# A change to a kernel

A Trainium2 kernel in raw Bass. Each change is traced through the code before it is run; then its result is given, and at the end why.

## The inputs

From the reference program:

~~~python
D_MODEL = 1024
BATCH = 1
SEQ = 256
DEPTH = 1
CTX_LEN = 256
GRID_W = 64
GLA_HEADS = 4
GLA_DK = 128
GLA_DV = 256
GLA_RANK = 16
GLA_TAU = 16.0
GLA_CHUNK = 64
GLA_QK = GLA_HEADS * GLA_DK
GLA_V = GLA_HEADS * GLA_DV
RET_HEADS = 4
RET_DK = 128
RET_DV = 256
RET_CHUNK = 128
RET_QK = RET_HEADS * RET_DK
RET_V = RET_HEADS * RET_DV
ROPE_BASE = 10000.0
N_GROUPS = 4
EXPERTS_PER_GROUP = 8
N_EXPERTS = N_GROUPS * EXPERTS_PER_GROUP
TOP_K = 2
EXPERT_FF = 256
MOE_BLOCK = 128
NORM_EPS = 1e-6
IN_SPLITS = (GLA_QK, GLA_QK, GLA_V, GLA_V, GLA_RANK, GLA_RANK,
             RET_QK, RET_QK, RET_V, RET_V, D_MODEL, D_MODEL)
IN_WIDTH = sum(IN_SPLITS)
HEAD_DIM = 64
ROPE_THETA = 10000.0
EPS = 1e-6
ATTN_SCALE = HEAD_DIM ** -0.5
Q_BLOCK = 128
DSA_HEADS = 8
DSA_Q_RANK = 256
DSA_KV_RANK = 128
IDX_HEADS = 8
IDX_DIM = 64
IDX_SCALE = IDX_HEADS ** -0.5 * IDX_DIM ** -0.5
DSA_TOPK_MAX = 256
NSA_HEADS = 8
NSA_KV_HEADS = 2
NSA_GROUP = NSA_HEADS // NSA_KV_HEADS
CMP_BLOCK = 32
def setup_inputs(seed=0):
    out = dict(first_inputs(seed))
    for name, value in second_inputs(seed + 1).items():
        if name != "x":
            out[name + "_2"] = value
    return out
def setup_inputs(seed=0):
    import zlib
    import numpy as np
    out = dict(_drawn_inputs(seed))
    spreads = {}
    factors = {'b_router_group': 8.0,
     'b_router_expert': 2.759,
     'norm1_g_2': 2.772,
     'dsa_cq_g_2': 3.261,
     'dsa_ckv_g_2': 8.0,
     'idx_k_ln_g_2': 3.867,
     'idx_k_ln_b_2': 4.706,
     'dsa_qn_g_2': 8.0,
     'dsa_kn_g_2': 8.0,
     'nsa_cmp_pe_2': 8.0,
     'nsa_qn_g_2': 8.0,
     'nsa_kn_g_2': 8.0,
     'norm2_g_2': 8.0,
     'mem_norm_g_2': 8.0,
     'xq_norm_g_2': 8.0,
     'xk_norm_g_2': 8.0,
     'norm3_g_2': 9.602}
    for name, (base, spread) in spreads.items():
        noise = np.random.default_rng([zlib.crc32(name.encode()), seed]).standard_normal(out[name].shape)
        drawn = base * np.exp(spread * noise) if base else spread * noise
        out[name] = __import__('jax').numpy.asarray(drawn.astype(out[name].dtype))
    for name, factor in factors.items():
        out[name] = (out[name] * factor).astype(out[name].dtype)
    return out
~~~

## The kernel

This version passes the check below. Parts that the changes do not touch are left out, as marked.

~~~python
import numpy as np
import concourse.bass as bass
from concourse import mybir
from contextlib import ExitStack
F32 = mybir.dt.float32
U32 = mybir.dt.uint32
ALU = mybir.AluOpType
ACT = mybir.ActivationFunctionType
AX = mybir.AxisListType
P = 128
L = 256
NT = L // P
D = 1024
KD = D // P
# ... lines 15 to 26 left out
BIG = 1e30
# ... lines 28 to 30 left out
NCMP = 15
# ... lines 32 to 40 left out
def const_layout():
    sizes = [("ident", P), ("perm", P), ("upper", P), ("ones", P), ("lower", P), ("after", P),
             ("before", P), ("decay", HEADS * 2 * L), ("qdec", 2 * HEADS * L), ("kdec", 16),
             ("cosf", L), ("sinf", L), ("cos2", 64), ("sin2", 64), ("nsin2", 64), ("cosc", 32), ("sinc", 32),
             ("causal", 384), ("cmask", 30), ("tie4", 4), ("tie32", 32), ("slots", 64)]
    at, where = 0, {}
# ... lines 47 to 50 left out
def constants():
# ... lines 52 to 54 left out
        at, m = where[name]
# ... lines 56 to 92 left out
    tri = np.where(i[None, :] <= i[:, None], 0.0, -BIG)
    put("causal", np.concatenate([tri, np.zeros((P, P)), tri], 1))
    put("cmask", np.where(end <= s.T[:, :, None], 0.0, -BIG))
# ... lines 96 to 111 left out
    at, where = 0, {}
# ... lines 113 to 118 left out
def plan():
    sums, freed = [], []
    def tile(*names):
        sums.extend(names)
        freed.append(("sum", len(sums)))
# ... lines 124 to 182 left out
    sums.append("kcT")
    tile("pj6")
# ... lines 185 to 201 left out
NO = {name: n for n, name in enumerate(SUMS)}
# ... lines 203 to 212 left out
def program(nc, stream, cdram, coldram, rowdram, biasdram, x, ctxt, cvec, wlr_d, wr_d, mem, wukv_d, out):
# ... lines 214 to 217 left out
    with st:
# ... lines 219 to 259 left out
        def C(name):
            at, n = where[name]
            return consts[:, at:at + n]
# ... lines 263 to 276 left out
        ident, ones = C("ident"), C("ones")
        hl = hTl[:, :].rearrange("p (k t) -> p k t", k=KD)
        hc = hTc[:, :].rearrange("p (k t) -> p k t", k=KD)
        QK, V, ST, FA, LC, LL, CX, SC, GT = 0, 4096, 8192, 12288, 14336, 16384, 18432, 24576, 25600
# ... lines 281 to 325 left out
        first_rows, second_rows = region(LC + 2560, D), C("qdec").rearrange("p (q n) -> p q n", q=2)
# ... lines 327 to 344 left out
        h1T = region(FA, KD, L)
# ... lines 346 to 352 left out
        def RT(q):
            return RTs[q // 8][:, q % 8, :]
# ... lines 355 to 357 left out
        BL = region(6656, 2, 32, NCMP)
        KC, VC = region(7616, 2, HD), region(7744, 2, HD)
        KCD = region(7872, 2, 2, HD)
        kcT = region(8128, 2, 16)
# ... lines 362 to 371 left out
        iacc, ibias = region(21120, 384), region(21504, 384)
# ... lines 373 to 389 left out
        turn_tables = C("decay")[:, 0:1536].rearrange("p (n f i e) -> p n f i e", n=6, f=2, i=NT)
        NSA_Q, DSA_Q, DSA_K, SLC_K, WIN_K, PLAIN = range(6)
        bank = [st.enter_context(nc.psum_tensor(f"bank{k}", [P, 512], F32)) for k in range(8)]
# ... lines 393 to 404 left out
        sum_ready, sum_taken = sem("sum_ready"), sem("sum_taken")
# ... lines 406 to 444 left out
        cs_ready, cs_sub, cs_exp = sem("cs_ready"), sem("cs_sub"), sem("cs_exp")
        s_ready, s_max, probs, pt_ready, pt_taken, av_done = (
            sem("s_ready"), sem("s_max"), sem("probs"), sem("pt_ready"), sem("pt_taken"), sem("av_done"))
# ... lines 448 to 457 left out
        STEPS = 12
# ... lines 459 to 476 left out
        def _(sp):
# ... lines 478 to 494 left out
            for t in range(MOE_AT):
# ... lines 496 to 498 left out
                elif t == 3:
                    sp.dma_start(xr[:, 0:2, :], ctxt.rearrange("b (i p) d -> p (b i) d", p=P)).then_inc(ctx_in, 16)
                    load_ada(1)
                elif t == 5:
# ... lines 503 to 517 left out
            for s in range(RING):
                kind, n = FREED[MOE_AT + s - RING]
                assert kind == "sum"
# ... lines 521 to 557 left out
        def _(pool):
# ... lines 559 to 574 left out
            c2, s2, n2 = (C(name).rearrange("p (i e) -> p i e", i=NT) for name in ("cos2", "sin2", "nsin2"))
# ... lines 576 to 592 left out
            for kv in range(2):
                kv16 = kbT[:, kv, :].rearrange("p (m l) -> p l m", l=16)
                for a in range(2):
                    pool.tensor_tensor(BL[:, kv, 16 * a:16 * a + 16, :], kv16[:, :, a:a + NCMP],
                                       pe_cols[:, kv, 16 * a:16 * a + 16].unsqueeze(2).broadcast_to([P, 16, NCMP]),
                                       ALU.add).then_inc(bl_ready, 1)
        @block.scalar
        def _(act):
# ... lines 601 to 604 left out
            def take(name):
                assert NO[name] == taken.n, (name, SUMS[taken.n])
# ... lines 607 to 773 left out
            for i in range(8):
                if i + 1 < 4:
                    decays(i + 1)
                elif i < 7:
# ... lines 778 to 811 left out
            for name in ("g1a", "g1b", "mod2"):
                b = take(name)
                if name == "mod2":
# ... lines 815 to 820 left out
                    continue
# ... lines 822 to 883 left out
            assert taken.n == MOE_SUMS
# ... lines 885 to 924 left out
            for k in (0, 2):
                act.wait_ge(raw_ready, RAW["pj"][0] + k + 1)
                for n in range(2):
                    ins = act.activation(h1T[:, 2 * k + n, :], bank[(NO["pj0"] + k) % NB][:, 256 * n:256 * n + 256], ACT.Copy,
# ... lines 929 to 986 left out
            def turned_heads(n):
                copy(f"hT{n}", RTs[n // 4][:, 2 * n % 8:2 * n % 8 + 2, :])
            def turned_key(name, q):
                b = take(name)
                act.activation(RT(q), b[:, 0:256], ACT.Copy).then_inc(sum_taken, 1)
# ... lines 992 to 997 left out
            for n in TURNS[:2]:
                turned_heads(n)
# ... lines 1000 to 1014 left out
            for kv, dst in (("ck", KC), ("cv", VC)):
                for g in range(2):
                    b = take(f"{kv}{g}")
                    act.activation(dst[0:NCMP, g, :], b[0:NCMP, 0:HD], ACT.Copy).then_inc(sum_taken, 1)
                    taken.one()
            act.wait_ge(head_ms, 5)
            act.activation(hrt[0:NCMP, 48:50], hms[0:NCMP, 48:50], ACT.Sqrt).then_inc(head_rt, 1)
# ... lines 1022 to 1024 left out
            for n in TURNS[2:5]:
                turned_heads(n)
            heads_root(6, (0, 8))
            preload(ACT.Exp)
            def pair_exps(s):
                act.wait_ge(s_max, s + 1)
                for half in range(2):
                    for i, (a, z) in enumerate(TILES):
                        ins = act.activation(sS[s % 3][:, half, a:z], sS[s % 3][:, half, a:z], ACT.Exp, scale=-1.0,
                                             bias=nmax[:, s % 2, 2 * half + i:2 * half + i + 1],
                                             accum_out=pair_sum[:, s % 2, 2 * half + i:2 * half + i + 1])
                ins.then_inc(probs, 1)
            def pair_turned(m):
                for half in range(2):
                    act.wait_ge(pt_ready, 2 * turn_no(m) + half + 1)
                    if m >= 2:
                        act.wait_ge(av_done, 2 * m - 2)
                    act.activation(pT[m % 2][:, half, :], bank[2 + half][:, 0:384], ACT.Copy).then_inc(pt_taken, 1)
            def compressed_turned(n):
                for c in range(2):
                    act.wait_ge(pt_ready, 2 * (6 + 2 * n) + c + 1)
                    act.activation(PCT[0:NCMP, 8 * n + 4 * c:8 * n + 4 * c + 4, :],
                                   bank[2 + c][0:NCMP, :].rearrange("p (a b) -> p a b", a=4), ACT.Copy).then_inc(pt_taken, 1)
            def out_copied(k):
                act.activation(oT2[:, k:k + 2, :], bank[k // 2 % 2][:, :].rearrange("p (a b) -> p a b", a=2),
                               ACT.Copy).then_inc(o_read, 1)
            pair_exps(0)
            for n in TURNS[5:7]:
                turned_heads(n)
            b = take("kcT")
            act.activation(kcT[:, :, 0:NCMP], b[:, 0:32].rearrange("p (g n) -> p g n", g=2)[:, :, 0:NCMP],
# ... lines 1056 to 1070 stand in the diff
                    act.wait_ge(cs_sub, 1)
                    act.activation(cS, cS, ACT.Exp, scale=-1.0).then_inc(cs_exp, 1)
                if s >= 4:
                    pair_turned(s - 2)
                if s in (7, 8):
                    compressed_turned(s - 7)
                if s == 10:
                    act.wait_ge(av_done, 16)
                    out_copied(4)
                    out_copied(6)
            act.wait_ge(av_done, 20)
            out_copied(0)
            act.wait_ge(av_done, 24)
            out_copied(2)
            preload(ACT.Sqrt)
            def chunk_squares(k):
                for i in range(NT):
                    piece_squares(hlat[:, i, 256 * k:256 * k + 256], tm[1][:, 256 * i:256 * i + 256], sp[:, i, k:k + 1])
            folded("ao0", [parts_o], [parts_o[:, 3, :]])
            act.wait_ge(sum_taken, NO["ao0.3"] + 1)
            chunk_squares(0)
            raw_turned("xq", 0, hT3, col("norm2", 0))
            raw_turned("xq", 1, hT3, col("norm2", 2))
            folded("ao1", [parts_o], [parts_o[:, 3, :]])
            chunk_squares(1)
            act.wait_ge(sum_taken, NO["ao1.3"] + 1)
            raw_turned("xq", 2, hT3, col("norm2", 4))
            raw_turned("xq", 3, hT3, col("norm2", 6))
            chunk_squares(2)
            chunk_squares(3)
            act.wait_ge(means, 6)
# ... lines 1102 to 1109 left out
            def query_exps(n):
                act.wait_ge(s_max, STEPS + n + 1)
# ... lines 1112 to 1116 left out
            def query_turned(m):
                act.wait_ge(pt_ready, 2 * STEPS + 4 + m + 1)
                if m >= 2:
                    act.wait_ge(av_done, 2 * STEPS + m - 1)
                act.activation(xPT[m % 2], bank[(NO["xp00"] + 2 + m % 2) % NB][:, :], ACT.Copy).then_inc(pt_taken, 1)
# ... lines 1122 to 1157 left out
            assert taken.n == len(SUMS)
        @block.tensor
        def _(pe):
            t = Count()
            done = Count()
            def tile():
                n = t.n
                pe.wait_ge(tile_loaded[n % RING], 16 * (n // RING + 1))
                t.one()
                return ring[:, n % RING, :].rearrange("p (k n) -> p k n", k=KD)
            def fresh(name):
                n = done.n
                assert NO[name] == n, (name, SUMS[n])
                if n >= NB:
                    pe.wait_ge(sum_taken, n - NB + 1)
                done.one()
                return bank[n % NB]
            def feature_rows(name, w, h):
                b = fresh(name)
# ... lines 1177 to 1181 left out
            def token_rows(name, w, h):
                b = fresh(name)
                for i in range(NT):
                    for k in range(KD):
                        mm = pe.matmul(b[:, 256 * i:256 * i + 256], h[:, k, 128 * i:128 * i + 128], w[:, k, :],
                                       start=(k == 0), stop=(k == KD - 1))
                mm.then_inc(sum_ready, 1)
            def folded(name, w0, w1, acts, features=False):
                at, part, fold = folded_at(name)
                assert at == done.n
# ... lines 1192 to 1227 left out
            def turn(name, src, k):
                turn_into(fresh(name), src, k)
# ... lines 1230 to 1238 left out
            def token_chunk(b, w, h, c):
                for k in (2 * c, 2 * c + 1):
                    for i in range(NT):
                        mm = pe.matmul(b[:, 256 * i:256 * i + 256], h[:, k, 128 * i:128 * i + 128], w[:, k, :],
                                       start=(k == 0 and i == 0), stop=(k == KD - 1), skip_group_check=True)
                return mm
# ... lines 1245 to 1264 left out
            b = fresh("xk0")
            for c in range(4):
                pe.wait_ge((raw_act, raw_dve)[c % 2], c // 2 + 1)
                mm = token_chunk(b, w, mT2, c)
            mm.then_inc(sum_ready, 1)
            token_rows("xk1", tile(), mT2)
# ... lines 1271 to 1292 left out
            token_rows("xv0", tile(), mT2)
# ... lines 1294 to 1303 left out
            token_chunk(bank[7], w, mT2, 0)
            modulation_turned(1)
            for c in range(1, 4):
                mm = token_chunk(bank[7], w, mT2, c)
# ... lines 1308 to 1312 left out
            b = fresh("lr")
# ... lines 1314 to 1339 left out
            after, before = C("after"), C("before")
            for d in range(2):
                for s in range(2):
                    b = fresh(f"e{d}{s}")
# ... lines 1344 to 1354 left out
            for name, kd, v, n in (("sg", kd_g, gvc, 4), ("sr", kd_r, rvc, 8)):
                pe.wait_ge(ctxk_ready, n)
                for h in range(HEADS):
                    b = fresh(f"{name}{h}")
# ... lines 1359 to 1364 left out
            def before_factors(i):
                b = fresh(f"fac{i}")
                if i < HEADS:
                    c = slice(128 * i, 128 * i + 128)
# ... lines 1369 to 1372 left out
                else:
                    mm = pe.matmul(b[:, :], C("perm"), rqk[:, i - HEADS, :, :], start=True, stop=True)
                mm.then_inc(sum_ready, 1)
            before_factors(0)
            token_rows("gate0", tile(), hl)
            for i in range(8):
# ... lines 1379 to 1399 left out
                if i < 7:
                    before_factors(i + 1)
                    token_rows(f"gate{i + 1}", tile(), hl)
# ... lines 1403 to 1405 left out
                for j in range(NT):
                    o = O[i % 2][:, 256 * j:256 * j + 256]
                    c = slice(128 * j, 128 * j + 128)
# ... lines 1409 to 1414 left out
                if i in AD_AT:
                    modulation(fresh(f"ad{AD_AT[i]}"), 0, 1).then_inc(sum_ready, 1)
            folded("mg0", tile(), tile(), [(hl, folds_h)])
            def spread(name, b2, n0):
                b = fresh(name)
# ... lines 1420 to 1431 left out
            for k in range(8):
                b = fresh(f"ot{k}")
# ... lines 1434 to 1445 left out
            b = fresh("rc")
# ... lines 1447 to 1462 left out
            turns = [fresh("yt11"), fresh("yt10")]
            pe.wait_ge(sum_taken, NO["yt00"] + 1)
            begun = []
            for j in range(2):
                begun.append((fresh(f"wo{j}"), tile()))
                for c in range(2):
                    token_chunk(*begun[j], yT, c)
# ... lines 1470 to 1473 left out
            for j in range(4):
                if j < 2:
                    for c in range(2, 4):
                        mm = token_chunk(*begun[j], yT, c)
                    mm.then_inc(sum_ready, 1)
                else:
                    token_rows(f"wo{j}", tile(), yT)
# ... lines 1481 to 1485 left out
            b = fresh("rt")
# ... lines 1487 to 1503 left out
            fresh("rank")
            b = bank[3]
            both = oh.rearrange("p j e -> p (j e)")
            pe.matmul(b[:, 0:64], C("before"), both, start=True, stop=True)
            pe.matmul(b[:, 64:128], ones, both, start=True, stop=True).then_inc(sum_ready, 1)
            assert t.n == MOE_AT and done.n == MOE_SUMS
# ... lines 1510 to 1599 left out
            b = fresh("pj0")
            for c in range(4):
                pe.wait_ge((raw_act, raw_dve)[c % 2], RAW["pj"][1 + c % 2] + c // 2 + 1)
                mm = token_chunk(b, w, h1T, c)
            mm.then_inc(sum_ready, 1)
            for j in range(1, 3):
                token_rows(f"pj{j}", tile(), h1T)
            pe.wait_ge(cT_ready, 1)
            for name, tiles in (("cT0", (0, 1)), ("cT1", (2,))):
                b = fresh(name)
# ... lines 1610 to 1617 left out
            def low_rank(name, q):
                for j in range(NT):
                    b = fresh(f"{name}{j}")
# ... lines 1621 to 1625 left out
            b = fresh("kvd")
# ... lines 1627 to 1630 left out
            token_rows("pj3", tile(), h1T)
            b = fresh("kb")
# ... lines 1633 to 1637 left out
            def turn_heads(n):
                b = fresh(f"hT{n}")
# ... lines 1640 to 1645 left out
            def pair_of_scores(at, qpair, kpair, ready):
                for i, (a, z) in enumerate(TILES):
                    for half in range(2):
                        r = slice(64 * half, 64 * half + 64)
                        mm = pe.matmul(bank[at + half][:, a:z], RT(qpair)[r, 128 * i:128 * i + 128],
                                       RT(kpair)[r, 0:z - a], start=True, stop=True)
# ... lines 1652 to 1657 left out
            def turn_key(name, q):
                b = fresh(name)
# ... lines 1660 to 1670 left out
            token_rows("pj4", tile(), h1T)
            pe.wait_ge(bl_ready, 4)
            for kv, name in enumerate(("ck", "cv")):
                tile()
                w = ring[:, (t.n - 1) % RING, :].rearrange("p (l e) -> p l e", l=32)
                bs = [fresh(f"{name}{g}") for g in range(2)]
                for l in range(32):
                    for g in range(2):
                        r = slice(64 * g, 64 * g + 64)
                        mm = pe.matmul(bs[g][0:NCMP, 0:HD], BL[r, kv, l, :], w[r, l, :], start=(l == 0), stop=(l == 31))
                        if l == 31:
                            mm.then_inc(sum_ready, 1)
            token_rows("pj5", tile(), h1T)
# ... lines 1684 to 1690 left out
            def pair_scores(s):
                q, k, _ = pair_step(s)
                pair_of_scores(4 + 2 * (s % 2), q, k, s_ready)
            def pair_turn(m):
                pe.wait_ge(pair_norm, m + 1)
                for half in range(2):
                    n = 2 * turn_no(m) + half
                    if n >= 2:
                        pe.wait_ge(pt_taken, n - 1)
                    for c in range(3):
                        mm = pe.transpose(bank[2 + half][:, 128 * c:128 * c + 128], sS[m % 3][:, half, 128 * c:128 * c + 128], ident)
                    mm.then_inc(pt_ready, 1)
            def pair_values(m):
                v = pair_step(m)[2]
                p = (m // 2 if m < H2 else m - H2)
                b = bank[p // 2]
                at = 256 * (p % 2)
                if m in (8, 10):
                    pe.wait_ge(o_read, (m - 6) // 2)
                pe.wait_ge(pt_taken, 2 * turn_no(m) + 2)
                for k in range(2):
                    for half in range(2):
                        mm = pe.matmul(b[64 * half:64 * half + 64, at + 128 * k:at + 256], v(k),
                                       pT[m % 2][:, half, 256 * k:256 * k + 256 - 128 * k],
                                       start=(m in (0, 4, 8, 10) and k == 0), stop=(k == 1 and m >= H2), skip_group_check=True)
                        if k == 1:
                            mm.then_inc(av_done, 1)
            def compressed_turn(n):
                cS5 = cS.rearrange("p (a i h n) -> p a i h n", a=2, i=NT, h=4)
                pe.wait_ge(cs_norm, 1)
                for c in range(2):
                    pe.wait_ge(pt_taken, 2 * (6 + 2 * n) + c - 1)
                    for m in range(4):
                        h, j = divmod(8 * n + 4 * c + m, 2)
                        mm = pe.transpose(bank[2 + c][0:NCMP, 128 * m:128 * m + 128], cS5[:, h % 2, j, h // 2, 0:NCMP], ident)
                    mm.then_inc(pt_ready, 1)
            pe.wait_ge(idx_relu, 6)
            pair_scores(0)
            pe.wait_ge(idx_relu, 8)
            pair_scores(1)
            for n in TURNS[5:7]:
                turn_heads(n)
            pe.wait_ge(kc_ready, 1)
            b = fresh("kcT")
            for g in range(2):
# ... lines 1736 to 1777 stand in the diff
                            h = 2 * p + half
                            pe.matmul(bank[p // 2][64 * half:64 * half + 64, 256 * (p % 2):256 * (p % 2) + 256],
                                      VC[0:NCMP, p // 2, :], PCT[0:NCMP, 2 * h:2 * h + 2, :],
                                      start=False, stop=False, skip_group_check=True)
            pe.wait_ge(o_read, 4)
            folded("ao0", tile(), tile(), [(oT2, folds_o)])
            pe.wait_ge(sum_taken, NO["ao0.3"] + 1)
            for k in range(2):
                turn_raw(k, bank[4 + 2 * k], bank[5 + 2 * k])
            folded("ao1", tile(), tile(), [(oT2, folds_o)])
            w = tile()
            b = fresh("xq0")
            for c in range(4):
                if c == 2:
                    pe.wait_ge(sum_taken, NO["ao1.3"] + 1)
                    for k in range(2):
                        turn_raw(2 + k, bank[4 + 2 * k], bank[5 + 2 * k])
                raw_turned("xq", c)
                mm = token_chunk(b, w, hT3, c)
            mm.then_inc(sum_ready, 1)
            w = tile()
            at = NO["xq1"]
            pe.wait_ge(sum_taken, at - NB + 1)
            b = bank[at % NB]
            for c in range(4):
                if c == 2:
                    pe.wait_ge(sum_taken, NO["xq0"] + 1)
                    turn("xqT0", qx, 0)
                    assert done.n == at
                    done.one()
                mm = token_chunk(b, w, hT3, c)
# ... lines 1809 to 1822 left out
            for n in range(XH + 1):
                if n < XH:
                    pe.wait_ge(pair_norm, STEPS + n + 1)
                    if n >= 2:
                        pe.wait_ge(pt_taken, 2 * STEPS + 4 + n - 1)
# ... lines 1828 to 1833 left out
                if m >= 0:
                    if m >= 2:
                        pe.wait_ge(ox_ready, m - 1)
                    pe.wait_ge(pt_taken, 2 * STEPS + 4 + m + 1)
# ... lines 1838 to 1842 left out
            for j in range(2):
                tile()
                w = ring[:, (t.n - 1) % RING, :].rearrange("p (k n) -> p k n", k=4)
                for i in range(NT):
                    b = fresh(f"xp{j}{i}")
# ... lines 1848 to 1857 left out
            b = fresh("ff0")
# ... lines 1859 to 1915 left out
            assert done.n == len(SUMS) and t.n == len(FREED)
        @block.vector
        def _(dve):
            step = Count()
            def W(ins):
                ins.then_inc(dve_step, 1)
                dve.wait_ge(dve_step, step.one())
# ... lines 1923 to 2077 left out
            kdec = C("kdec").rearrange("p (d s h) -> p d s h", d=2, s=2)
# ... lines 2079 to 2105 left out
            def ret_factors(i):
                h = i - HEADS
                f = fac[i % 2]
                qdec = C("qdec").rearrange("p (d h t) -> p d h t", d=2, h=HEADS)
                cs = C("cosf").unsqueeze(1).broadcast_to([P, 2, L])
                sn = C("sinf").unsqueeze(1).broadcast_to([P, 2, L])
# ... lines 2112 to 2124 left out
            def decayed(i):
# ... lines 2126 to 2128 left out
                dve.tensor_tensor(scT[i % 2], X[:, :], C("decay")[:, 512 * h:512 * h + 512], ALU.mult).then_inc(scores_taken, 1)
            for i in range(8):
                if i < HEADS:
# ... lines 2132 to 2137 left out
                    up = C("upper").bitcast(U32)
# ... lines 2139 to 2141 left out
                elif i < 7:
# ... lines 2143 to 2145 left out
                elif i < 7:
# ... lines 2147 to 2201 left out
            def branch_added(p, n):
                c = slice(256 * n, 256 * n + 256)
# ... lines 2204 to 2280 left out
            S(dve.tensor_tensor(sel, sel, C("tie4").unsqueeze(1).broadcast_to([P, NT, 4]), ALU.mult))
# ... lines 2282 to 2286 left out
            S(dve.tensor_scalar(sel, sel, -1.0, BIG, ALU.add, ALU.mult))
# ... lines 2288 to 2294 left out
            def first_max(oh, vmax):
# ... lines 2296 to 2299 left out
                S(dve.tensor_tensor(oh, oh, C("tie32").unsqueeze(1).broadcast_to([P, NT, 32]), ALU.mult))
# ... lines 2301 to 2306 left out
            S(dve.scalar_tensor_tensor(e1, oh1, -1e38, e1, ALU.mult, ALU.add))
# ... lines 2308 to 2329 left out
            def overflow():
                dve.tensor_reduce(r2[11][:, 0:1], rank[:, 1, :, :].rearrange("p j e -> p (j e)"), AX.X, ALU.max).then_inc(sum_taken, 1)
                dve.wait_ge(sum_taken, NO["rank"] + 1)
                dve.tensor_scalar(over_i[:, :], r2[11][:, 0:1], float(CT), None, ALU.is_gt).then_inc(over_ready, 1)
            slots = C("slots")[:, 0:CT].unsqueeze(1).broadcast_to([P, 8, CT])
            def experts(R, r, first):
# ... lines 2336 to 2355 left out
                for n in range(PAIRS):
# ... lines 2357 to 2373 left out
                    for m in range(2):
                        dve.wait_ge(R.y_ready, r * (2 * PAIRS) + (2 * n + m + 1 + 2 * R.ahead))
                        c = slice(512 * m, 512 * m + 512)
                        for g in range(2):
                            own = slice(64 * g, 64 * g + 64)
# ... lines 2379 to 2392 left out
            for k in (1, 3):
                dve.wait_ge(raw_ready, RAW["pj"][0] + k + 1)
                for n in range(2):
                    ins = dve.tensor_scalar(h1T[:, 2 * k + n, :], bank[(NO["pj0"] + k) % NB][:, 256 * n:256 * n + 256],
# ... lines 2397 to 2474 left out
            dve.tensor_scalar(hms[:, 40:42], hms[:, 40:42], 1.0 / HD, EPS, ALU.mult, ALU.add).then_inc(head_ms, 1)
            dve.wait_ge(idx_q_ready, 1)
            T(turn_heads(R[:, :, 0:8, :], R2[:, :, 0:8, :], DSA_Q, 8))
            dve.wait_ge(head_rt, 3)
            T(dve.reciprocal(hms[:, 40:42], hrt[:, 40:42]))
            T(dve.reciprocal(hms[:, 16:32], hrt[:, 16:32]))
            settle()
            kd = R[:, :, 16, :]
            T(dve.tensor_scalar(hms[:, 16:32], hms[:, 16:32], -HD ** -0.5, None, ALU.mult))
            W(dve.tensor_tensor(kd, kd, hms[:, 40:42].unsqueeze(2).broadcast_to([P, NT, HD]), ALU.mult))
            T(turn_one(kd, R2[:, :, 26, :], DSA_K))
            turn_copy(27).then_inc(heads_ready, 1)
            def idx_added(h):
                dve.wait_ge(idx_relu, h + 1)
                for i, (a, z) in enumerate(TILES):
                    w = wsc[:, i, h:h + 1]
                    if h == 0:
                        ins = dve.tensor_scalar(iacc[:, a:z], rel[0][:, a:z], w, None, ALU.mult)
                    else:
                        ins = dve.scalar_tensor_tensor(iacc[:, a:z], rel[h % 4][:, a:z], w, iacc[:, a:z], ALU.mult, ALU.add)
                    if i == 0:
                        T(ins)
                    else:
# ... lines 2498 to 2503 stand in the diff
                    T(dve.max(top8[:, 8 * i:8 * i + 8], iacc[:, a:z]))
                settle()
# ... lines 2506 to 2514 stand in the diff
            for _ in range(3):
                top_round()
            dve.wait_ge(head_sq, 3)
            W(dve.tensor_reduce(hms[:, 32:40], hsq[:, 0:512].rearrange("p (n e) -> p n e", e=HD), AX.X, ALU.add))
            dve.tensor_scalar(hms[:, 32:40], hms[:, 32:40], 1.0 / HD, EPS, ALU.mult, ALU.add).then_inc(head_ms, 1)
            dve.wait_ge(head_rt, 4)
            W(dve.reciprocal(hms[:, 32:40], hrt[:, 32:40]))
            for i in range(NT):
                T(dve.tensor_tensor(kh[:, i, :, :, :],
                                    p2[:, i, KV0 + 256:KV0 + 768].rearrange("p (r v e) -> p r v e", r=2, e=HD)[:, :, 0:2, :],
                                    hms[:, 32 + 4 * i:36 + 4 * i].rearrange("p (r g) -> p r g", r=2).unsqueeze(3).broadcast_to([P, 2, 2, HD]),
                                    ALU.mult))
            settle()
            dve.wait_ge(heads_ready, 2)
            for i in range(NT):
                a, b = (v[:, 256 * i:256 * i + 256].rearrange("p (r g e) -> p r g e", r=2, g=2) for v in (ta, tb))
                gc, gs = (turn_tables[:, SLC_K:WIN_K + 1, f, i, :].unsqueeze(2).broadcast_to([P, 2, 2, HD]) for f in range(2))
                T(dve.tensor_tensor(a, kh[:, i, :, :, :], gc, ALU.mult))
                T(dve.tensor_tensor(b[:, :, :, 0:32], kh[:, i, :, :, 32:64], gs[:, :, :, 0:32], ALU.mult))
                T(dve.tensor_tensor(b[:, :, :, 32:64], kh[:, i, :, :, 0:32], gs[:, :, :, 32:64], ALU.mult))
            settle()
            a, b = (v[:, 0:512].rearrange("p (i n) -> p i n", i=NT) for v in (ta, tb))
            a, b = (v.rearrange("p i (n e) -> p i n e", n=4) for v in (a, b))
# ... lines 2538 to 2544 left out
                a = t1[0:parts, 0:32 * nh].rearrange("p (h e) -> p h e", e=32)
                b = t2[0:parts, 0:32 * nh].rearrange("p (h e) -> p h e", e=32)
                cb = cos[0:parts].unsqueeze(1).broadcast_to([parts, nh, 32])
                sb_ = sin[0:parts].unsqueeze(1).broadcast_to([parts, nh, 32])
                x1, x2 = src[:, :, 0:32], src[:, :, 32:64]
                for half, (u, v, op) in enumerate(((x1, x2, ALU.subtract), (x2, x1, ALU.add))):
                    T(dve.tensor_tensor(a, u, cb, ALU.mult))
                    W(dve.tensor_tensor(b, v, sb_, ALU.mult))
                    for dst in dsts:
                        T(dve.tensor_tensor(dst[:, :, 32 * half:32 * half + 32], a, b, op))
                    settle()
            def compressed_keys():
                dve.wait_ge(sum_taken, NO["cv1"] + 1)
                W(dve.tensor_tensor(kr[0:NCMP], KC[0:NCMP], KC[0:NCMP], ALU.mult))
                W(dve.tensor_reduce(hms[0:NCMP, 48:50], kr[0:NCMP], AX.X, ALU.add))
                dve.tensor_scalar(hms[0:NCMP, 48:50], hms[0:NCMP, 48:50], 1.0 / HD, EPS, ALU.mult, ALU.add).then_inc(head_ms, 1)
                dve.wait_ge(head_rt, 5)
                W(dve.reciprocal(hms[0:NCMP, 48:50], hrt[0:NCMP, 48:50]))
                W(dve.tensor_tensor(KC[0:NCMP], KC[0:NCMP], hms[0:NCMP, 48:50].unsqueeze(2).broadcast_to([NCMP, 2, HD]), ALU.mult))
                W(dve.tensor_tensor(KC[0:NCMP], KC[0:NCMP],
                                    row("kn_cmp")[0:NCMP].unsqueeze(1).broadcast_to([NCMP, 2, HD]), ALU.mult))
                rotate(KC[0:NCMP], [KCD[0:NCMP, :, 0, :], KCD[0:NCMP, :, 1, :]], C("cosc"), C("sinc"), NCMP, 2)
                dve.memset(ss[:, 3:4], 0.0).then_inc(kc_ready, 1)
            def queries_turned(n):
# ... lines 2569 to 2574 stand in the diff
                dve.tensor_scalar(q, q, 1.0 / HD, EPS, ALU.mult, ALU.add).then_inc(head_ms, 1)
            def queries_root(n):
                q = hms[:, 8 * n:8 * n + 8]
                dve.wait_ge(head_rt, 6 + n)
                W(dve.reciprocal(q, hrt[:, 8 * n:8 * n + 8]))
                W(dve.tensor_scalar(q, q, -HD ** -0.5, None, ALU.mult))
            T(dve.memset(cS, 0.0))
            top_round()
            compressed_keys()
# ... lines 2584 to 2589 stand in the diff
                dve.wait_ge(s_ready, 2 * s + 2)
                if s >= 3:
                    dve.wait_ge(pt_ready, 2 * turn_no(s - 3) + 2)
                mask = C("causal") if s < H2 else ibias
                for half in range(2):
                    h = (2 * (s // 2) if s < H2 else 2 * (s - H2)) + half
                    for i, (a, z) in enumerate(TILES):
                        at = 8 * (h // 4) + 4 * i + h % 4 if s < H2 else 16 + 8 * i + h
                        ins = dve.tensor_tensor_reduce(sS[s % 3][:, half, a:z], bank[4 + 2 * (s % 2) + half][:, a:z], mask[:, a:z],
                                                       hms[:, at:at + 1], 3e38, ALU.add, ALU.min,
                                                       nmax[:, s % 2, 2 * half + i:2 * half + i + 1])
                ins.then_inc(s_max, 1)
            def pair_weighted(m):
                dve.wait_ge(probs, m + 1)
                W(dve.reciprocal(pair_sum[:, m % 2, :], pair_sum[:, m % 2, :]))
                for half in range(2):
                    for i, (a, z) in enumerate(TILES):
                        r = pair_sum[:, m % 2, 2 * half + i:2 * half + i + 1]
                        pr = sS[m % 3][:, half, a:z]
                        if m < H2:
                            h = 2 * (m // 2) + half
                            ins = dve.tensor_scalar(pr, pr, r, gates[:, i, h, 1 + m % 2:2 + m % 2], ALU.mult, ALU.mult)
                        else:
                            ins = dve.tensor_scalar(pr, pr, r, None, ALU.mult)
                ins.then_inc(pair_norm, 1)
            c16 = cS.rearrange("p (g n) -> p g n", n=16)[:, :, 0:NCMP]
            c8 = cS.rearrange("p (a i h n) -> p i a h n", a=2, i=NT, h=4)[:, :, :, :, 0:NCMP]
            cm = C("cmask").rearrange("p (i n) -> p i n", i=NT)
            q4 = hms[:, 0:16].rearrange("p (u i b a) -> p a i u b", u=2, i=NT, b=2)
            def compressed_masked():
                dve.wait_ge(cs_ready, 2)
                for par in range(2):
                    for i in range(NT):
                        at = 8 * par + 4 * i
                        T(dve.tensor_tensor(c16[:, at:at + 4, :].rearrange("p (u b) n -> p u b n", u=2),
                                            bank[4 + par][:, 384 + 64 * i:448 + 64 * i].rearrange("p (u b n) -> p u b n", u=2, b=2)[:, :, :, 0:NCMP],
                                            q4[:, par, i, :, :].unsqueeze(3).broadcast_to([P, 2, 2, NCMP]), ALU.mult))
                settle()
                for i in range(NT):
                    T(dve.tensor_tensor(c8[:, i, :, :, :], c8[:, i, :, :, :],
                                        cm[:, i, :].unsqueeze(1).unsqueeze(1).broadcast_to([P, 2, 4, NCMP]), ALU.subtract))
                settle()
                W(dve.tensor_reduce(cmx, c16, AX.X, ALU.min))
                W(dve.tensor_scalar(cmx, cmx, BIG / 10, None, ALU.min))
                dve.tensor_tensor(c16, c16, cmx.unsqueeze(2).broadcast_to([P, 16, NCMP]), ALU.subtract).then_inc(cs_sub, 1)
            def compressed_weighted():
                dve.wait_ge(cs_exp, 1)
                W(dve.tensor_reduce(crs, c16, AX.X, ALU.add))
                W(dve.tensor_scalar(crs, crs, 1e-30, None, ALU.max))
                W(dve.reciprocal(crs, crs))
                dve.wait_ge(gates_ready, 1)
                c4 = crs.rearrange("p (a i h) -> p a i h", a=2, i=NT)
                for par in range(2):
                    T(dve.tensor_tensor(c4[:, par, :, :], c4[:, par, :, :], gates[:, :, par:8:2, 0], ALU.mult))
                settle()
# ... lines 2645 to 2668 stand in the diff
                at, part, fold = folded_at(name)
                rows = lambda i, n: hlat[:, i, 512 * p + 256 * n:512 * p + 256 * n + 256]
                b, q = part_banks(at, 0), parts_o
                weights_fold(name, *ring_tiles(AO_AT + 2 * p))
                dve.wait_ge(sum_taken, at)
                dve.wait_ge(sum_ready, at + 1)
                dve.wait_ge(part_taken, part + 3)
                T(dve.tensor_tensor(rows(0, 0), rows(0, 0), q[:, 3, :], ALU.add))
                T(dve.tensor_tensor(q[:, 1, :], b[0], q[:, 1, :], ALU.subtract))
                T(dve.tensor_tensor(rows(0, 1), rows(0, 1), b[0], ALU.add))
                dve.wait_ge(sum_ready, at + 2)
                T(dve.tensor_tensor(q[:, 2, :], b[1], q[:, 0, :], ALU.add))
                settle()
                dve.tensor_tensor(rows(0, 1), rows(0, 1), q[:, 2, :], ALU.add).then_inc(sum_taken, 1)
                T(dve.tensor_tensor(rows(1, 1), rows(1, 1), q[:, 1, :], ALU.add))
                dve.wait_ge(sum_ready, at + 3)
                T(dve.tensor_tensor(q[:, 0, :], b[2], q[:, 2, :], ALU.add))
                settle()
                T(dve.tensor_tensor(rows(1, 0), rows(1, 0), q[:, 0, :], ALU.add))
                settle()
                dve.tensor_tensor(rows(1, 1), rows(1, 1), q[:, 0, :], ALU.add).then_inc(sum_taken, 2)
                dve.wait_ge(sum_ready, at + 4)
                dve.tensor_tensor(rows(1, 0), rows(1, 0), b[3], ALU.subtract).then_inc(sum_taken, 1)
            dve.wait_ge(o_read, 3)
# ... lines 2693 to 2709 left out
            def query_max(n):
                dve.wait_ge(s_ready, 2 * STEPS + n + 1)
# ... lines 2712 to 2717 left out
            def query_weighted(n):
                dve.wait_ge(probs, STEPS + n + 1)
# ... lines 2720 to 2724 left out
            def out_copied(m):
                dve.wait_ge(av_done, 2 * STEPS + m + 1)
# ... lines 2727 to 2830 left out
def column_tile(w, at, width=TC):
# ... lines 2832 to 2836 left out
def stream_of(a):
# ... lines 2838 to 2842 left out
    for at, n in ((gqa, 2), (gka, 2), (gva, 4), (rka, 2), (rva, 4), (rqa, 2)):
# ... lines 2844 to 2852 left out
        for w, at in ((win, mga), (win, mga + 1024), (a["w_branch_gla"][0], 0), (a["w_branch_ret"][0], 0)):
# ... lines 2854 to 2859 left out
    at = 0
# ... lines 2861 to 2876 left out
    assert len(s) == ADA_AT
# ... lines 2878 to 2917 left out
~~~

## The check

Each version is built for the chip and then run in the instruction-level simulator with its race detector on. The run must end, and the outputs must be finite and agree with the reference within bounds. A version can fail by a data race, a semaphore race, a deadlock, NaN or inf, wrong values, a read of memory that it has not written, or a refusal by the build. The simulator fills memory that was never written with NaN and refuses most reads of bytes that still belong to an earlier tile. The race detector takes semaphore waits and drains, with what follows from them, as order. Queue order serves between TensorE's matmuls and transposes, except in the row-tile case below; on another engine it does not order a compute instruction's write after an earlier compute instruction's read, whatever the distance. It also counts as data races, when nothing orders them, two engines on one PSUM bank and 32-partition quadrant, reads included; two matmuls from different row tiles of one tiling mode into one bank and quadrant; and two Pool instructions in which different Q7 cores both read or both write the same 16 partitions, the cores being counted from each operand's start partition. A wait on an engine's compute instruction covers its earlier compute instructions. Most reads of SBUF or PSUM bytes last written under another tensor's name are refused, padding included.

## Change 1, to the kernel above

~~~diff
--- before.py
+++ after.py
@@ -1056,15 +1056,16 @@
                            ACT.Copy).then_inc(sum_taken, 1)
             taken.one()
             pair_exps(1)
+            pair_exps(2)
+            pair_turned(0)
             project(6)
             query_squares(1)
-            pair_turned(0)
-            turned_heads(3)
-            pair_exps(2)
+            pair_turned(1)
+            pair_exps(3)
             heads_root(7, (8, 16))
             preload(ACT.Exp)
-            pair_turned(1)
-            for s in range(3, STEPS + 2):
+            turned_heads(3)
+            for s in range(4, STEPS + 2):
                 if s < STEPS:
                     pair_exps(s)
                 if s == 4:
@@ -1736,42 +1737,50 @@
                 mm = pe.transpose(b[:, 16 * g:16 * g + NCMP], KCD[0:NCMP, g, :, :].rearrange("p a b -> p (a b)"),
                                   ident[0:NCMP, 0:NCMP])
             mm.then_inc(sum_ready, 1)
-            token_rows("pj6", tile(), h1T)
             pe.wait_ge(s_max, 1)
             pair_scores(2)
-            pe.wait_ge(sum_taken, NO["pj6"] + 1)
+            w = tile()
+            b = fresh("pj6")
+            token_chunk(b, w, h1T, 0)
+            token_chunk(b, w, h1T, 1)
+            pe.wait_ge(sum_taken, NO["kcT"] + 1)
             pair_turn(0)
             pe.wait_ge(s_max, 2)
             pair_scores(3)
+            token_chunk(b, w, h1T, 2)
+            token_chunk(b, w, h1T, 3).then_inc(sum_ready, 1)
+            pair_turn(1)
             pe.wait_ge(heads_ready, 5)
-            pe.wait_ge(pt_taken, 2)
             turn_heads(3)
+            pe.wait_ge(sum_taken, NO["pj6"] + 1)
+            pair_values(0)
             pe.wait_ge(sum_taken, NO["hT3"] + 1)
-            pair_turn(1)
-            pair_values(0)
-            for s in range(4, STEPS + 3):
+            def compressed_scores():
+                for j in range(NT):
+                    for hh in range(4):
+                        for par in range(2):
+                            r = slice(64 * par, 64 * par + 64)
+                            h = 2 * hh + par
+                            at = 384 + 64 * j + 16 * hh
+                            mm = pe.matmul(bank[4 + par][:, at:at + NCMP], RT(4 + h // 2)[r, 128 * j:128 * j + 128],
+                                           kcT[r, h // 4, 0:NCMP], start=True, stop=True)
+                            if (j, hh) == (1, 3):
+                                mm.then_inc(cs_ready, 1)
+            for s in range(4, STEPS + 4):
                 if s < STEPS:
                     pe.wait_ge(s_max, s - 1)
                     if s == 6:
                         pe.wait_ge(cs_sub, 1)
+                    pair_scores(s)
                     if s == 4:
-                        for j in range(NT):
-                            for hh in range(4):
-                                for par in range(2):
-                                    r = slice(64 * par, 64 * par + 64)
-                                    h = 2 * hh + par
-                                    at = 384 + 64 * j + 16 * hh
-                                    mm = pe.matmul(bank[4 + par][:, at:at + NCMP], RT(4 + h // 2)[r, 128 * j:128 * j + 128],
-                                                   kcT[r, h // 4, 0:NCMP], start=True, stop=True)
-                                    if (j, hh) == (1, 3):
-                                        mm.then_inc(cs_ready, 1)
-                    pair_scores(s)
-                if s in (8, 9):
-                    compressed_turn(s - 8)
-                if s - 2 < STEPS:
-                    pair_turn(s - 2)
-                pair_values(s - 3)
-                if s == 9:
+                        compressed_scores()
+                        continue
+                if s in (9, 10):
+                    compressed_turn(s - 9)
+                if s - 3 < STEPS:
+                    pair_turn(s - 3)
+                pair_values(s - 4)
+                if s == 10:
                     pe.wait_ge(pt_taken, 18)
                     for p in range(4):
                         for half in range(2):
@@ -2498,6 +2507,9 @@
                         ins.then_inc(idx_taken, 1)
                         dve.wait_ge(idx_taken, h + 1)
             rounds = Count()
+            def best_masked():
+                W(dve.tensor_scalar(ibias, iacc, -2e38, -BIG, ALU.is_gt, ALU.mult))
+                W(dve.tensor_tensor(ibias, ibias, C("causal"), ALU.add))
             def top_round():
                 rounds.one()
                 for i, (a, z) in enumerate(TILES):
@@ -2506,9 +2518,6 @@
                 for i, (a, z) in enumerate(TILES):
                     T(dve.match_replace(iacc[:, a:z], top8[:, 8 * i:8 * i + 8], iacc[:, a:z], -3e38))
                 settle()
-                if rounds.n == 8:
-                    W(dve.tensor_scalar(ibias, iacc, -2e38, -BIG, ALU.is_gt, ALU.mult))
-                    W(dve.tensor_tensor(ibias, ibias, C("causal"), ALU.add))
             for h in range(H2):
                 idx_added(h)
             W(dve.tensor_tensor(iacc, iacc, C("causal"), ALU.add))
@@ -2569,6 +2578,7 @@
                 dve.wait_ge(sum_taken, NO[f"pj{5 + n}"] + 1)
                 src = p2[:, :, Q0 + 256 * n:Q0 + 256 * n + 256].rearrange("p i (h e) -> p i h e", h=4)
                 turn_heads(src, R2[:, :, 8 + 4 * n:12 + 4 * n, :], NSA_Q, 4, qa, qb).then_inc(heads_ready, 1)
+            def queries_means(n):
                 dve.wait_ge(head_sq, 4 + n)
                 q = hms[:, 8 * n:8 * n + 8]
                 W(dve.tensor_reduce(q, hsq[:, 512 * n:512 * n + 512].rearrange("p (n e) -> p n e", e=HD), AX.X, ALU.add))
@@ -2584,6 +2594,7 @@
             top_round()
             top_round()
             queries_turned(0)
+            queries_means(0)
             top_round()
             queries_root(0)
             def pair_masked(s):
@@ -2645,24 +2656,27 @@
                 dve.tensor_tensor(c16, c16, crs.unsqueeze(2).broadcast_to([P, 16, NCMP]), ALU.mult).then_inc(cs_norm, 1)
             pair_masked(0)
             pair_masked(1)
+            top_round()
+            assert rounds.n == 8
             pair_weighted(0)
+            pair_masked(2)
             pair_weighted(1)
-            top_round()
+            best_masked()
+            pair_masked(3)
+            pair_weighted(2)
+            queries_means(1)
             queries_turned(1)
-            for s in range(2, STEPS + 1):
-                if s == 4:
-                    queries_root(1)
+            queries_root(1)
+            pair_weighted(3)
+            for s in range(4, STEPS + 1):
                 if s < STEPS:
                     pair_masked(s)
                 if s == 4:
                     compressed_masked()
-                elif s == 5:
+                    continue
+                if s == 5:
                     compressed_weighted()
-                elif rounds.n < 8:
-                    top_round()
-                if s >= 3:
-                    pair_weighted(s - 1)
-            assert rounds.n == 8
+                pair_weighted(s - 1)
             dve.wait_ge(x2_ready, 2)
             def added_rows(p):
                 name = f"ao{p}"
~~~

### Trace

1. Hunks in order.
- ACT: `pair_exps(2)` and `pair_turned(0)` move before `project(6)`, `pair_turned(1)` and `pair_exps(3)` before `heads_root(7, ...)`, `turned_heads(3)` last; the loop starts at 4. Touches sS, nmax, pair_sum, pT, s_max, probs, pt_taken.
- PE: pj6 is split into chunks around `pair_turn(0)` and `pair_scores(3)`; `pair_turn(1)` precedes `turn_heads(3)`; `pair_values(0)` waits for pj6. `compressed_scores()` (banks 4 and 5, columns 384 up) now follows `pair_scores(4)`. Turns lag by 3, values by 4, `compressed_turn` runs at s = 9, 10, and the compressed values at s = 10.
- DVE: `best_masked` leaves `top_round`; `queries_means` is split from `queries_turned`; the pair steps are reordered; at s = 4 a `continue` follows `compressed_masked()`.

2. Startup waits: is there a cycle? DVE `pair_weighted(0)` needs probs 1, from ACT `pair_exps(0)`. `pair_masked(2)` needs s_ready 6, from PE `pair_scores(2)`, which needs s_max 1. PE `pair_turn(0)` needs pair_norm 1, already given. ACT `pair_exps(2)` needs s_max 3, then `pair_turned(0)` needs pt_ready 2. PE `pair_scores(3)` needs s_max 2, then chunks 2 and 3 raise sum_ready, which releases `project(6)`. PE `pair_turn(1)` needs pair_norm 2 and pt_taken 1, then 2; ACT gives the latter before `project(6)`. DVE `pair_masked(3)` needs s_ready 8 and pt_ready 2. ACT `pair_exps(3)` needs s_max 4. DVE `queries_means(1)` needs head_sq 5, from `query_squares(1)`, ahead of `pair_exps(3)` on ACT. `queries_root(1)` needs head_rt 7, from `heads_root(7)`. `turn_heads(3)` needs heads_ready 5, from `queries_turned(1)`, which precedes `queries_root(1)`. No cycle.

3. Is a two-slot buffer overwritten early? `pair_exps(2)` writes pair_sum slot 0, read by `pair_weighted(0)`. It waits s_max 3, raised by `pair_masked(2)`, which DVE issues after `pair_weighted(0)`; a wait on an engine's compute instruction covers its earlier compute instructions. `pair_exps(3)` with s_max 4 stands likewise behind `pair_weighted(1)`. `pair_masked(2)` writes nmax slot 0, read by `pair_exps(0)`; DVE waited probs 1 before it. `pair_masked(3)` follows probs 2. `pair_masked(3)` writes sS[0] after `dve.wait_ge(pt_ready, 2 * turn_no(s - 3) + 2)`, which is turn 0. Closed.

4. Does pT hold? `pair_turned(2)` waits av_done 2, from `pair_values(0)`, which PE issues before its loop. At s = 5 PE runs `pair_turn(2)` and `pair_values(1)`; ACT runs `pair_turned(2)` in its own s = 4 trip, and `pair_exps(5)` follows it. DVE s = 5 `pair_masked(5)` needs pt_ready of turn 2, and PE needs s_max 4 to reach it. Closed.

5. Turn numbering: PE turns 0 to 5 through s = 8, then compressed 0 and turn 6 at s = 9, then compressed 1 and turn 7 at s = 10. `compressed_turned` counts on positions 6 and 8, and ACT takes turn 5, compressed 0, turn 6, compressed 1. They match. The compressed values wait pt_taken 18, which is nine turns, through compressed 1. `out_copied(4)` waits av_done 16, from `pair_values(7)` at PE s = 11, after those values. Closed.

6. Rounds: 3, then one after the cS memset, two, one after `queries_means(0)`, one after `pair_masked(1)`, which makes 8, so `assert rounds.n == 8` holds. ibias is ready before its first use at s = 8. Closed.

7. Banks of pj6 and hT3: pj6 stays half summed while `pair_turn(0)` writes banks 2 and 3. NB and the position of pj6 in SUMS are left out, so this cannot be settled from the printed lines. The waits placed (kcT before banks 2 and 3, pj6 before bank 0) suit a rotation over four banks, but nothing is concluded.

8. s = 4 on PE: is `compressed_scores()` ordered against the reader of banks 4 and 5? PE waits `pe.wait_ge(s_max, s - 1)`, that is s_max 3, so `pair_masked(2)` has finished with banks 4 and 5. `pair_scores(4)` goes to `4 + 2 * (s % 2)`, banks 4 and 5, and raises s_ready. The increment line in `pair_of_scores` is left out, but `2 * s + 2` for pairs and `2 * STEPS + n + 1` afterwards fix two increments a pair, so s_ready reaches 10 at the end of `pair_scores(4)`. PE then issues 16 matmuls into `bank[4 + par][:, at:at + NCMP]`, with `at` from 384 up, without any further wait.

9. The DVE side: `pair_masked(4)` waits s_ready 10 and `pt_ready, 2 * turn_no(1) + 2`. The second comes from `pair_turn(1)`, earlier in the PE stream. Its `tensor_tensor_reduce` then reads `bank[4 + 2 * (s % 2) + half][:, a:z]`, banks 4 and 5 on all 128 partitions. The first DVE wait that covers the compressed matmuls is `dve.wait_ge(cs_ready, 2)` inside `compressed_masked()`, which DVE reaches after `pair_masked(4)`.

10. Could some other edge order them? Reads before the matmuls would need PE to wait s_max 5, which it does only at s = 6. Matmuls before the reads would need DVE to wait on cs_ready or a later PE semaphore before `pair_masked(4)`; it waits on neither. Before the change the compressed matmuls stood ahead of `pair_scores(4)`, so s_ready 10 covered them. That cover is gone.

11. Do disjoint columns help? The scores occupy columns 0 to 383 and the compressed scores columns 384 up, so no bytes are shared. The Trainium skill's PSUM page says that two engines on the same bank and 32-partition quadrant collide whatever the columns, reads included, and the check counts that as a data race. The compressed matmuls write all four quadrants (128 query rows). The suspicion stands.

12. Row tiles on the new order: `pair_scores(4)` puts rows 64*half into bank 4+half, and the compressed scores put rows 64*par into bank 4+par. Each bank sees one row tile, so there is no TensorE conflict. `pair_scores(6)` still waits cs_sub 1. Closed.

13. Weighing: the waits make no cycle, and the slot buffers and counters hold. The PE writes of `compressed_scores()` into banks 4 and 5 and the DVE reads of `pair_masked(4)` have no order on any schedule, and the race detector should report them. The expected first failure is this PSUM bank conflict, at s = 4.

Verdict before the run: it fails with a data race (chance of passing: 4 in 100).

### Result

The version failed with a data race.

~~~text
PsumBankConflict: PSUM bank conflict (core 0): DVE READ(bank4) and the earlier PE WRITE(bank4) both use PSUM bank 4, partitions 0-31, and nothing orders them: the earlier instruction is PE instruction #2785 and engine DVE is only synchronized with PE instructions through #2774.
Prior Instruction I-6961 :  PE Matmult out=[dt.float32@bank4_set+464:[[512, 128], [1, 15]]] in=[dt.float32@arena_set+8128:[[26624, 64], [1, 15]], dt.float32@hTl_set+1408:[[2048, 64], [1, 128]]] start_tensor_calc=True stop_tensor_calc=True tile_size=(64, 128) tile_position=(0, 0) 
Current Instruction I-9867 : DVE TENSOR_TENSOR_REDUCE_ADD_MIN wait:S[pt_ready]>=4 out=[dt.float32@arena_set+23296:[[26624, 128], [1, 128]], dt.float32@arena_set+9888:[[26624, 128], [1, 1]]] in=[dt.float32@bank4_set:[[512, 128], [1, 128]], dt.float32@consts_set+5776:[[6290, 128], [1, 128]], 300000000000000000000000000000000000000, dt.float32@hms_set+8:[[64, 128], [1, 1]]] isa_opcode=174 verify=True op_name=TENSOR_TENSOR_REDUCE_ADD_MIN rd1_en=True subdim=0 shape=CustomDveShape.TTSS imm2=0.0 row=1 perf_max=0 stateful=False 
~~~

## Trying a fix

Steps 8 to 10 found it. Offset 464 is `384 + 64 * j + 16 * hh` at j = hh = 1, par = 0: the eleventh compressed matmul. #2785 therefore stands eleven after #2774, the last of `pair_scores(4)`. Issuing the compressed matmuls before that pair puts them under s_ready 10.

~~~diff
--- before.py
+++ after.py
@@ -1772,7 +1772,8 @@
                     if s == 6:
                         pe.wait_ge(cs_sub, 1)
+                    if s == 4:
+                        compressed_scores()
                     pair_scores(s)
                     if s == 4:
-                        compressed_scores()
                         continue
                 if s in (9, 10):
~~~

s_max 3 releases banks 4 and 5 before the compressed matmuls; s_ready 10 then covers them for `pair_masked(4)`. `compressed_masked()` still waits for cs_ready 2, and `pair_scores(6)` for cs_sub 1. No count changes, and each bank keeps its row tile. The later turns, numbered copies and value sums appear consistent. The remaining risk is a second fault, hidden by the first, in regions whose layouts are left out. Chance of passing: 88 in 100.

The patched version passed the check.

The run confirms that the order holds in the simulator and that no second fault was hidden; the patched version was not run on a chip. The patch cures the fault with no added wait. It gives up one part of the change, the start of `pair_scores(4)` ahead of the compressed matmuls. A wait `pe.wait_ge(s_max, 5)` before `compressed_scores()` in the changed order would also order them (not run).

## Why change 1 failed

The rule is in the check and in the Trainium skill's PSUM page: two engines on one bank and quadrant collide even at disjoint columns. Before the change, queue order put the compressed matmuls ahead of the increments that DVE waits for, so that one wait covered both. A chip would be exposed too, with `PSUM_COLLISION` and wrong read data when the accesses overlap (not run).

The trace in hindsight. The forecast was right. Steps 8 to 11 decided it, and they hold. Recounted: 16 matmuls, s_max 3 at s = 4 and 5 at s = 6, eight rounds, and nine turns for pt_taken 18 all hold. Step 7 left the pj6 bank rotation open because NB is not printed, and step 8 inferred the s_ready increments from the waits. The failing run stopped at s = 4 and did not reach the later counts of step 5. The patched version leaves the turn lag, the pj6 split and the round placement of steps 5 to 7 as they were, and it passed.

To carry over. When matmuls into a bank are moved behind the increment that releases another engine's read of that bank, check that the reader waits on something after them, or that they wait for the read to finish. Disjoint columns of one PSUM bank and quadrant give no protection.
